# A change to a kernel

A Trainium2 kernel in Tile. Each change is traced through the code before it is run; then its result is given, and at the end why.

## The inputs

From the reference program:

~~~python
D_MODEL = 2048
BATCH = 1
SEQ = 256
DEPTH = 1
RWKV_HEAD_DIM = 64
RWKV_WIDTH = D_MODEL // 2
RWKV_HEADS = RWKV_WIDTH // RWKV_HEAD_DIM
DECAY_LORA = 64
ICLR_LORA = 64
GATE_LORA = 160
RWKV_GN_EPS = 64e-5
NSA_HEAD_DIM = 64
NSA_WIDTH = D_MODEL // 2
NSA_HEADS = NSA_WIDTH // NSA_HEAD_DIM
NSA_KV_HEADS = 4
NSA_GROUP = NSA_HEADS // NSA_KV_HEADS
NSA_KV_WIDTH = NSA_KV_HEADS * NSA_HEAD_DIM
CMP_BLOCK = 32
CMP_STRIDE = 16
SEL_BLOCK = 64
N_SEL = 8
WINDOW = 512
QUERY_BLOCK = 128
REL_BUCKETS = 32
REL_MAX_DIST = 128
D_FF = 4 * D_MODEL
NORM_EPS = 1e-6
NEG_INF = -1e30
FORCE_SCORE = 1e4
RWKV_COLS = 3 * RWKV_WIDTH + DECAY_LORA + ICLR_LORA + GATE_LORA
NSA_COLS = NSA_WIDTH + 6 * NSA_KV_WIDTH + 3 * NSA_HEADS
MERGE_COLS = 2 * D_MODEL
IN_COLS = RWKV_COLS + NSA_COLS + MERGE_COLS
kernel_name = 'rwkv7_nsa_hybrid_block'
_first_inputs = setup_inputs
~~~

The reference program's inputs, by name, type and shape:

~~~text
x: float32 [1, 256, 2048]
c: float32 [1, 2048]
w_ada: float32 [1, 2048, 12288]
b_ada: float32 [1, 12288]
norm1_g: float32 [1, 2048]
norm2_g: float32 [1, 2048]
w_in: float32 [1, 2048, 10064]
rwkv_mu: float32 [1, 3360]
rwkv_w0: float32 [1, 1024]
rwkv_w2: float32 [1, 64, 1024]
rwkv_a0: float32 [1, 1024]
rwkv_a2: float32 [1, 64, 1024]
rwkv_g2: float32 [1, 160, 1024]
rwkv_k_k: float32 [1, 1024]
rwkv_k_a: float32 [1, 1024]
rwkv_r_k: float32 [1, 16, 64]
rwkv_ln_w: float32 [1, 1024]
rwkv_ln_b: float32 [1, 1024]
cmp_pe_k: float32 [1, 32, 64]
cmp_w1_k: float32 [1, 2048, 64]
cmp_w2_k: float32 [1, 64, 64]
cmp_pe_v: float32 [1, 32, 64]
cmp_w1_v: float32 [1, 2048, 64]
cmp_w2_v: float32 [1, 64, 64]
q_norm_g: float32 [1, 64]
k_norm_g: float32 [1, 3, 64]
rel_bias: float32 [32, 16]
w_o_rwkv: float32 [1, 1024, 2048]
w_o_nsa: float32 [1, 1024, 2048]
w_out: float32 [1, 2048, 2048]
w_up: float32 [1, 2048, 8192]
w_down: float32 [1, 8192, 2048]
~~~

## The kernel

This version passes the check below. Parts that the changes do not touch are left out, as marked.

~~~python
import contextlib
import math
from contextlib import ExitStack
import numpy as np
import concourse.bass as bass
import concourse.tile as tile
from concourse import mybir
from concourse._compat import with_exitstack
FT = mybir.dt.float32
FR = mybir.dt.float32r
AF = mybir.ActivationFunctionType
OP = mybir.AluOpType
AX = mybir.AxisListType
T = 256
D = 2048
KC = 16
FF = 8192
NEG = -1e30
C1 = -0.5 * math.exp(-0.5)
P_BADA, P_N1, P_N2, P_MU, P_A0, P_KK, P_KA, P_RK, P_LNW, P_LNB = 0, 96, 112, 128, 155, 163, 171, 179, 187, 195
P_QG, P_KG0, P_KG1, P_KG2, P_PEK, P_PEV, NPRM = 203, 204, 205, 206, 207, 223, 239
C_ID, C_MSK, C_HS, C_ONE, C_BLK, C_CUM, C_SEL, NCST = 0, 128, 192, 224, 225, 353, 609, 737
@with_exitstack
def block_kernel(ctx, tc, a):
    nc = tc.nc
    bands = {}
    @contextlib.contextmanager
    def prio(base):
        old = tc.cur_priority
        tc.cur_priority = bands.get(base, base)
        yield
        bands[base] = tc.cur_priority
        tc.cur_priority = old
    def pool(name, bufs, space=None):
        kw = {"space": space} if space else {}
        return ctx.enter_context(tc.tile_pool(name=name, bufs=bufs, **kw))
    cst = pool("cst", 1)
    rawp = pool("raw", 4)
    whip = pool("whi", 3)
    wlop = pool("wlo", 3)
# ... lines 41 to 47 left out
    px = pool("px", 4, bass.MemoryType.PSUM)
    dr = pool("dr", 1, bass.MemoryType.DRAM)
    def B16(name, shape, dt=FT):
        return b16.tile(shape, dt, name=name, tag="b16")
    def B8(name, shape, dt=FT):
        return b8.tile(shape, dt, name=name, tag="b8")
    def RAW(name, shape):
        return rawp.tile(shape, FT, name=name, tag="raw")
    def T2(name, shape, dt=FT):
        return t2.tile(shape, dt, name=name, tag="t2")
    def ST(name, shape, dt=FT):
        return stp.tile(shape, dt, name=name, tag="st")
    def PX(name, shape=(128, 512)):
        return px.tile(list(shape), FT, name=name, tag="px")
    def PM(name, shape=(128, 512)):
        return pmm.tile(list(shape), FT, name=name, tag="pm")
    V, S, PE = nc.vector, nc.scalar, nc.tensor
    def act(out, in_, func, **kw):
        return S.activation(out, in_, func, **kw).ins
    def tt(out, x, y, op):
        return V.tensor_tensor(out, x, y, op=op).ins
    def stt(out, x, s, y, op0, op1):
        return V.scalar_tensor_tensor(out, x, s, y, op0=op0, op1=op1).ins
    def ts(out, x, s1, s2, op0, op1):
        V.tensor_scalar(out, x, s1, s2, op0=op0, op1=op1)
    def mm(out, l, r, start=True, stop=True):
        PE.matmul(out, l, r, start=start, stop=stop, skip_group_check=True)
    def mm3(out, lh, ll, rh, rl, start, stop):
        mm(out, lh, rh, start, False)
        mm(out, lh, rl, False, False)
        mm(out, ll, rh, False, stop)
    STREAM = 0
    MAIN = 1 << 20
    START = -(1 << 20)
    tc.cur_priority = START
    sb = sbp.tile([128, D], FT, name="sb", tag="sb")
    crow = B8("crow", [1, D])
    nc.sync.dma_start(crow, a["c"])
    one1 = cst.tile([1, 128], FT, name="one1")
    V.memset(one1, 1.0)
    xn = B16("xn", [128, KC, T])
    xT = a["xT"].rearrange("(k p) t -> p k t", p=128)
    for i in range(4):
        nc.sync.dma_start(xn[:, 4 * i:4 * i + 4], xT[:, 4 * i:4 * i + 4])
    cs = cst.tile([128, C_BLK], FT, name="cs")
    nc.scalar.dma_start(cs, a["consts"][:, 0:C_BLK])
    prm = cst.tile([128, NPRM], FT, name="prm")
    nc.scalar.dma_start(prm, a["params"])
    ident = cs[:, C_ID:C_ID + 128]
    one = cs[:, C_ONE:C_ONE + 1]
    ones = one.to_broadcast([128, 128])
    msk = cs[:, C_MSK:C_MSK + 64]
    eps = cst.tile([128, 3], FT, name="eps")
    for i, e in enumerate((0.0, 1e-6, 64e-5)):
        V.memset(eps[:, i:i + 1], e)
    modc = cst.tile([128, 96], FT, name="modc")
    am = cst.tile([128, 32], FT, name="am")
    pd = cst.tile([128, 64], FT, name="pd")
# ... lines 106 to 109 left out
    ts(kam, prm[:, P_KA:P_KA + 8], -0.5, 1.0, OP.mult, OP.add)
    ts(qg8, prm[:, P_QG:P_QG + 1], 0.125, None, OP.mult, OP.bypass)
    for i in range(4):
        ps = PM("cps")
        mm(ps, one1, crow[:, i * 512:i * 512 + 512])
        o = sb[:, i * 512:i * 512 + 512]
        lastt = act(o, ps, AF.Tanh, scale=0.5)
        stt(o, o, 1.0, ps, OP.add, OP.mult)
    hold = []
    def behind():
        i = hold.pop() if hold else None
        return tc.issue_after(i) if i else contextlib.nullcontext()
    def ada_dot(r, s, start, out):
        with behind():
            V.tensor_tensor_reduce(out=r, in0=r, in1=s, scale=0.5, scalar=start,
                                    op0=OP.mult, op1=OP.add, accum_out=out)
    apb = [B16("ap0", [128, 2, D]), B16("ap1", [128, 2, D])]
    apn = [0]
    SLOTS = 2
    def ada_long(e):
        n = apn[0] if apn[0] < 4 else apn[0] % SLOTS
        r = apb[n // 2][:, n % 2]
        apn[0] += 1
        nc.sync.dma_start(r, a["w_ada_t"][e * 128:(e + 1) * 128])
        ada_dot(r, sb, prm[:, P_BADA + e:P_BADA + e + 1], modc[:, e:e + 1])
    def ada(e):
        part = sm.tile([128, 1], FT, name="adap", tag="sm1")
        for h in range(2):
            r = RAW("ar", [128, 1024])
            nc.sync.dma_start(r, a["w_ada_t"][e * 128:(e + 1) * 128, h * 1024:(h + 1) * 1024])
            ada_dot(r, sb[:, h * 1024:(h + 1) * 1024], part if h else prm[:, P_BADA + e:P_BADA + e + 1],
                    modc[:, e:e + 1] if h else part)
    rounds = [(0, 2), (2, 2), (4, 4), (8, 4), (12, 4)]
    for j in range(rounds[0][1]):
        ada_long(j)
        ada_long(16 + j)
    def split(raw, hi, lo):
        S.copy(hi, raw)
        with behind():
            tt(lo, raw, hi.bitcast(FT), OP.subtract)
    csr = cst.tile([128, NCST - C_BLK], FR, name="csr")
    cst2 = T2("cst2", [128, NCST - C_BLK])
    nc.scalar.dma_start(cst2, a["consts"][:, C_BLK:NCST])
    S.copy(csr, cst2)
    blk, cum, sel = csr[:, 0:128], csr[:, 128:384], csr[:, 384:512]
    def head_sums(ps, jp, x):
        mm(ps[32 * jp:32 * jp + 32], cs[:, C_HS:C_HS + 32], x)
    def spread(ps, jp, r):
        for k in range(2):
            mm(ps, sel[32 * jp:32 * jp + 2], r[k][32 * jp:32 * jp + 2], k == 0, k == 1)
    def parts(name, x):
        n = x.shape[0]
        r = [T2(name, [n, 512], FR) for _ in range(2)]
        split(x, r[0], r[1])
        return r
    lastw = [None]
    def weights(segs, W):
        with prio(STREAM):
            r = RAW("wr", [128, 2, W])
            for src, c0, w in segs:
                lastw[0] = nc.sync.dma_start(r[:, :, c0:c0 + w], src.rearrange("(k p) c -> p k c", p=128)).ins
            hi = whip.tile([128, 2, W], FR, name="whi", tag="whi")
            lo = wlop.tile([128, 2, W], FR, name="wlo", tag="wlo")
            split(r, hi, lo)
        return hi, lo
    starting = [True]
    later = []
    pace = [0, 0]
    def next_ada(f=ada):
        pace[1] += pace[0]
        while later and pace[1] >= 1:
            pace[1] -= 1
            with prio(STREAM):
                f(later.pop(0))
    def proj(segs_of, W, ms, rhi, rlo, kps, evac, banks=None, first=True, last=True):
        nb = (len(ms) + 1) // 2
        ps = banks or [PM("pp") for _ in range(nb)]
        for i, kp in enumerate(kps):
            hi, lo = weights(segs_of(kp), W)
            next_ada(ada_long if starting[0] else ada)
            todo = [[(k, m) for m in range(len(ms))] for k in range(2)]
            if 0 and i == len(kps) - 1 and nb == 2:
                todo = [[(k, m) for k in range(2) for m in range(len(ms)) if m // 2 == b] for b in range(2)]
            for part in todo:
                for k, m in part:
                    (c0, cw), kc = ms[m], 2 * kp + k
                    o = ps[m // 2][0:cw, (m % 2) * 256:(m % 2) * 256 + 256]
                    mm3(o, hi[:, k, c0:c0 + cw], lo[:, k, c0:c0 + cw], rhi[:, kc], rlo[:, kc],
                        first and i == 0 and k == 0 and m % 2 == 0, last and i == len(kps) - 1 and k == 1)
                yield
        if evac:
            with prio(STREAM):
                for b in range(nb):
                    evac(b, ps[b])
    queue = []
    def fill(n=1):
        for _ in range(n):
            while queue:
                step = next(queue[0], fill)
                if step == "wait":
                    return
                if step is not fill:
                    break
                queue.pop(0)
    def run(g):
        for _ in g:
            pass
    pss = PX("pss", (128, 256))
    sqs = T2("sqs", [128, 2, T])
    act(sqs, xn[:, 0:2], AF.Square)
    for i in range(1, 8):
        sq = T2("sq", [128, 2, T])
        act(sq, xn[:, 2 * i:2 * i + 2], AF.Square)
        tt(sqs, sqs, sq, OP.add)
    for k in range(2):
        mm(pss, ones, sqs[:, k], k == 0, k == 1)
    def log_exp(behind):
        with contextlib.ExitStack() as es:
            for i in behind:
                es.enter_context(tc.issue_after(i))
            return S.preload_act_table_set("natural_log_exp_and_others").ins
    def rsqrt(out, x, scale, ep, tmp):
        e0 = {0.0: 0, 1e-6: 1, 64e-5: 2}[ep]
        act(out, x, AF.Ln, scale=scale, bias=eps[0:x.shape[0], e0:e0 + 1])
        act(out, out, AF.Exp, scale=-0.5)
        tt(tmp, out, out, OP.mult)
        stt(tmp, x, ep / scale, tmp, OP.add, OP.mult)
        stt(tmp, tmp, -0.5 * scale, out, OP.mult, OP.mult)
        stt(out, out, 1.5, tmp, OP.mult, OP.add)
    rs = T2("rs", [128, T])
    with tc.issue_after(log_exp([lastt])):
        rsqrt(rs, pss, 1.0 / D, 1e-6, T2("rst", [128, T]))
    hhi = B16("hhi", [128, KC, T], FR)
    hlo = B16("hlo", [128, KC, T], FR)
    def affine(t, x, scale, r, shift, hi, lo, last=[None]):
        stt(t, x, scale, r, OP.mult, OP.mult)
        i = act(hi, t, AF.Identity, bias=shift)
        last[0] = stt(lo, t, shift, hi.bitcast(FT), OP.add, OP.subtract)
        return i
    def modulate(j0, n, src):
        last = [None]
        for j in range(j0, j0 + n, 2):
            hf = T2("hf", [128, 2, T])
            for i in range(2):
                affine(hf[:, i], src[:, j + i], am[:, j + i:j + i + 1], rs, modc[:, j + i:j + i + 1], hhi[:, j + i], hlo[:, j + i], last)
        return last[0]
    w_in = a["w_in"]
    def wseg(cols):
        def of(kp):
            out, c = [], 0
            for c0, w in cols:
                out.append((w_in[kp * 256:(kp + 1) * 256, c0:c0 + w], c, w))
                c += w
            return out
        return of
    prk = B16("prk", [128, 2, 8, T])
    pq = B8("pq", [128, 8, T])
    spq = dr.tile([128, 8, T], FT, name="spq")
    pl = cst.tile([128, 3, T], FT, name="pl")
    pvp = [PX("pvp") for _ in range(4)]
    M4 = [(i * 128, 128) for i in range(4)]
    def acc_evac(dst, first, last):
        def f(b, ps):
            d, rows, store = dst(b)
            s = ps[0:rows, 0:d.shape[1] * 256].rearrange("p (m t) -> p m t", t=T)
            if first:
                S.copy(d, s)
            else:
                tt(d, d, s, OP.add)
            if last and store is not None:
                nc.gpsimd.dma_start(store, d)
        return f
    groups = [([(3072, 256), (5920, 64), (3328, 32)], 352, [(0, 128), (128, 128), (256, 96)],
               lambda b: (pl[:, 0:2], 128, None) if b == 0 else (pl[0:96, 2:3], 96, None), None)]
    for i in (2, 3):
        groups.append(([(i * 512, 512)], 512, M4,
                       lambda b, i=i: (prk[:, i // 2, (i % 2) * 4 + 2 * b:(i % 2) * 4 + 2 * b + 2], 128, None), None))
    for i in range(2):
        groups.append(([(2048 + i * 512, 512)], 512, M4, None, pvp[2 * i:2 * i + 2]))
    for i in range(2):
        groups.append(([(i * 512, 512)], 512, M4,
                       lambda b, i=i: (prk[:, i // 2, (i % 2) * 4 + 2 * b:(i % 2) * 4 + 2 * b + 2], 128, None), None))
    for i in range(2):
        def dst(b, i=i):
            m = slice(4 * i + 2 * b, 4 * i + 2 * b + 2)
            return pq[:, m], 128, spq[:, m]
        groups.append(([(3360 + i * 512, 512)], 512, M4, dst, None))
    tc.cur_priority = MAIN
    for r, (j0, n) in enumerate(rounds):
        first, last = r == 0, r == len(rounds) - 1
        with prio(START + (1 << 18)):
            stt(am[:, j0:j0 + n], modc[:, 16 + j0:16 + j0 + n], 1.0, prm[:, P_N1 + j0:P_N1 + j0 + n], OP.add, OP.mult)
            lasth = modulate(j0, n, xn)
            if first:
                hold.extend([lasth] * 0 + [None])
        if not last:
            later.extend(e for j in range(j0 + n, sum(rounds[r + 1])) for e in (j, 16 + j))
            pace[:] = [len(later) / (len(groups) * n // 2 - 1), 0]
        for cols, W, ms, dst, banks in groups:
            g = proj(wseg(cols), W, ms, hhi, hlo, range(j0 // 2, (j0 + n) // 2),
                     dst and acc_evac(dst, first, last), banks, first or banks is None, last or banks is None)
            if last and dst and cols[0][0] >= 3360 and W == 512:
                queue.append(g)
            else:
                run(g)
        assert not later
    starting[0] = False
    pace[:] = [0.36, 0]
    skv = dr.tile([128, 8, T], FT, name="skv")
    sv = dr.tile([128, 2, 512], FT, name="sv")
    sma = dr.tile([128, 16, T], FT, name="sma")
    smb = dr.tile([128, 16, T], FT, name="smb")
    def park(dst):
        def f(b, ps):
            s = ST("park", [128, 512])
            S.copy(s, ps)
            nc.gpsimd.dma_start(dst(b).rearrange("p m t -> p (m t)"), s)
        return f
    def values():
        psv = [PM("psv") for _ in range(2)]
        for kp in range(8):
            hi, lo = weights(wseg([(5152, 256), (5664, 256)])(kp), 512)
            for k in range(2):
                kc = 2 * kp + k
                for t in range(2):
                    tok = slice(t * 128, t * 128 + 128)
                    mm(psv[t], hhi[:, kc, tok], hi[:, k], kc == 0, False)
                    mm(psv[t], hhi[:, kc, tok], lo[:, k], False, False)
                    mm(psv[t], hlo[:, kc, tok], hi[:, k], False, kc == 15)
                yield
        with prio(STREAM):
            for t in range(2):
                park(lambda b: sv[:, b:b + 1])(t, psv[t])
    for i, cols in enumerate(([(4384, 512)], [(4896, 256), (5408, 256)])):
        queue.append(proj(wseg(cols), 512, M4, hhi, hlo, range(8), park(lambda b, i=i: skv[:, 4 * i + 2 * b:4 * i + 2 * b + 2])))
    queue.append(values())
    for c0, dst in ((5968, sma), (8016, smb)):
        for g in range(4):
            queue.append(proj(wseg([(c0 + g * 512, 512)]), 512, M4, hhi, hlo, range(8),
                              park(lambda b, g=g, dst=dst: dst[:, 4 * g + 2 * b:4 * g + 2 * b + 2])))
    later.extend(range(32, 80))
    pace[0] = 0.25
    tc.cur_priority = MAIN + (1 << 18)
    pr8, pk8 = prk[:, 0], prk[:, 1]
    pv = B8("pv", [128, 8, T])
    def shift_mix(p, col, rows=slice(0, 128)):
        q = T2("shq", [128, T])
        act(q[rows], p, AF.Copy, scale=one_mu[rows, col:col + 1])
        stt(q[rows, 1:T], p[:, 0:T - 1], prm[rows, P_MU + col:P_MU + col + 1], q[rows, 1:T], OP.mult, OP.add)
        return q
    q0 = shift_mix(pl[:, 0], 24)
    twa = T2("twa", [65, T])
    V.memset(twa[64:65], 1.0)
    act(twa[0:64], q0[0:64], AF.Tanh)
    S.copy(pl[64:128, 0], q0[64:128])
    q1 = shift_mix(pl[:, 1], 25)
    act(pl[:, 1], q1, AF.Tanh, scale=0.5)
    q2 = shift_mix(pl[64:96, 2], 26, slice(64, 96))
    act(pl[64:96, 2], q2[64:96], AF.Tanh, scale=0.5)
    ts(pl[:, 1], pl[:, 1], 0.5, 0.5, OP.mult, OP.add)
    ts(pl[64:96, 2], pl[64:96, 2], 0.5, 0.5, OP.mult, OP.add)
    def rev(x):
        return x.rearrange("p (u t) -> p u t", u=2)[:, :, ::-1]
    def fwd(x):
        return x.rearrange("p (u t) -> p u t", u=2)
    gt = T2("gt", [48, T])
    act(rev(gt), fwd(pl[0:48, 2]), AF.Tanh, scale=0.5)
    ps = PX("gnp")
    for t in range(2):
        PE.transpose(ps[:, t * 48:t * 48 + 48], gt[:, t * 128:t * 128 + 128], ident[0:48, 0:48])
    gn = sm.tile([128, 2, 16, 3], FT, name="gn", tag="gn", bufs=1)
    ts(gn.rearrange("p t h b -> p (t h b)"), ps[:, 0:96], 0.5, 0.5, OP.mult, OP.add)
    with prio(STREAM):
        w2a = RAW("w2a", [65, 1024])
        nc.sync.dma_start(w2a, a["w2a"])
    thh, thl = B8("thh", [128, 2, 1024], FR), B8("thl", [128, 2, 1024], FR)
    for j in range(8):
        i, h = j // 4, j % 4
        act(pv[:, j], pvp[j // 2][:, (j % 2) * T:(j % 2) * T + T], AF.Copy, scale=one_mu[:, 16 + j:17 + j])
        stt(pv[:, j, 1:T], pvp[j // 2][:, (j % 2) * T:(j % 2) * T + T - 1], prm[:, P_MU + 16 + j:P_MU + 17 + j],
            pv[:, j, 1:T], OP.mult, OP.add)
    fill(3)
    for t in range(2):
        for h in range(2):
            ps = PX("zps")
            mm(ps, twa[:, t * 128:t * 128 + 128], w2a[:, h * 512:h * 512 + 512])
            th, cols = T2("th", [128, 512]), slice(h * 512, h * 512 + 512)
            act(th, ps, AF.Tanh, scale=0.5)
            act(thh[:, t, cols], th, AF.Identity, bias=one)
            stt(thl[:, t, cols], th, 1.0, thh[:, t, cols].bitcast(FT), OP.add, OP.subtract)
    fill(2)
    AR = B16("AR", [128, 64, 2, 32])
    BK = B16("BK", [128, 64, 2, 32])
    for j in range(8):
        ps = PX("gps")
        for t in range(2):
            for k, x in enumerate((thh, thl)):
                mm(ps[:, t * 256:t * 256 + 256], x[:, t, j * 128:j * 128 + 128], cum, t == 0 and k == 0, k == 1)
        v5 = ps.rearrange("p (u v c s) -> p u v c s", u=2, v=2, s=32)
        for u in range(2):
            act(AR[:, j * 8 + 4 * u:j * 8 + 4 * u + 4].rearrange("p c v s -> p v c s"), v5[:, u], AF.Exp, scale=-C1)
            act(BK[:, j * 8 + 4 * u:j * 8 + 4 * u + 4, 0], v5[:, u, 1], AF.Exp, scale=C1)
        if j % 2:
            fill(1)
    dec = cst.tile([128, 64], FT, name="dec")
    V.reciprocal(dec, AR[:, :, 0, 0])
    pace[0] = 0.3
    kkn = B8("kkn", [128, 8, T])
    tha = B8("tha", [128, 8, T])
    with prio(STREAM):
        a2 = RAW("a2", [128, 1024])
        nc.sync.dma_start(a2[64:128], a["a2"])
    for j in range(8):
        S.copy(pk8[:, j], shift_mix(pk8[:, j], 8 + j))
    thas = []
    for jp in range(4):
        ps = PX("aps")
# ... lines 427 to 429 left out
        for i in range(2):
            j = 2 * jp + i
            thas.append(act(tha[:, j], ps[:, i * T:i * T + T], AF.Tanh, scale=0.5, bias=a0h[:, j:j + 1]))
        fill(2)
    le = log_exp(thas)
    ps = PX("kss")
# ... lines 436 to 448 left out
        ps = PX("knb")
# ... lines 450 to 459 left out
    def jc(x):
        return x.rearrange("p j (c s) -> p (j c) s", s=32)
# ... lines 462 to 484 left out
    lsc = dr.tile([128, 1024], FT, name="lsc")
    msc = dr.tile([128, 1024], FT, name="msc")
    def packed(t):
        return lambda c2: bass.AP(tensor=t.tensor, offset=t.offset + c2 * 1024, ap=[[32, 32], [2048, 64], [1, 32]])
# ... lines 489 to 497 left out
        ps = PX("bps")
# ... lines 499 to 514 left out
    UV = B16("UV", [128, 8, 4, 128])
# ... lines 516 to 526 left out
        ps = PX("xps")
# ... lines 528 to 538 left out
        ps = PX("bkp")
# ... lines 540 to 553 left out
    def query_tile(jp):
        x = ST("qx", [128, 2, T])
        nc.scalar.dma_start(x, spq[:, 2 * jp:2 * jp + 2])
        return x
    def query_norms():
        ps = PX("qp")
        for jp in range(4):
            sq = T2("qs", [128, 512])
            act(sq, query_tile(jp).rearrange("p a t -> p (a t)"), AF.Square)
            head_sums(ps, jp, sq)
        r = T2("qr", [128, 512])
        rsqrt(r, ps, 1.0 / 64, 1e-6, T2("qt", [128, 512]))
        qr.extend(parts("qrp", r))
    def queries(jp):
        x, ps = query_tile(jp), PX("qb")
        spread(ps, jp, qr)
        for i in range(2):
            stt(rev(qn[:, 2 * jp + i]), fwd(x[:, i]), qg8, fwd(ps[:, i * T:i * T + T]), OP.mult, OP.mult)
    yn = B8("yn", [128, 2, 1024])
    def group_norm(t):
        y3 = yn[:, t].rearrange("p (h n) -> p h n", n=64)
        st = sm.tile([128, 3, 16], FT, name="gst", tag="gst", bufs=2)
        V.tensor_reduce(st[:, 0], y3, axis=AX.X, op=OP.add)
        ts(st[:, 0], st[:, 0], 1.0 / 64, None, OP.mult, OP.bypass)
        tt(y3, y3, st[:, 0][:, :, None].to_broadcast([128, 16, 64]), OP.subtract)
        for h in range(2):
            sq = T2("gsq", [128, 8, 64])
            act(sq, y3[:, 8 * h:8 * h + 8], AF.Square)
            V.tensor_reduce(st[:, 1, 8 * h:8 * h + 8], sq, axis=AX.X, op=OP.add)
        rsqrt(st[:, 0], st[:, 1], 1.0 / 64, 64e-5, st[:, 2])
        tt(y3, y3, st[:, 0][:, :, None].to_broadcast([128, 16, 64]), OP.mult)
# ... lines 585 to 592 left out
        def urows(hh):
            return UV[b0:b0 + 32, :, q, hh * 64:hh * 64 + 64]
# ... lines 595 to 647 left out
        elif c in (3, 5):
# ... lines 649 to 651 left out
    rb = sm.tile([32, 16], FT, name="rb", tag="rb", bufs=1)
# ... lines 653 to 655 left out
    ps = PX("fps")
# ... lines 657 to 660 left out
    fsc = dr.tile([16, 384], FT, name="fsc")
# ... lines 662 to 669 left out
    kc = kvb[:, 0:2048].rearrange("p (g b t) -> p g b t", g=4, b=2)
# ... lines 671 to 677 left out
        ps, pg = PX("ytp"), PX("gtp")
# ... lines 679 to 706 left out
    ps = PX("kp")
# ... lines 708 to 715 left out
        ps = PX("kb")
        spread(ps, b, r)
        at = P_KG1 + b
        stt(kr[:, 4 + 2 * b:6 + 2 * b], kr[:, 4 + 2 * b:6 + 2 * b], prm[:, at:at + 1], ps.rearrange("p (a t) -> p a t", a=2),
            OP.mult, OP.mult)
    for src in range(2):
        for dst in range(2):
            o = kc[dst * 64:dst * 64 + 64, src:4:2].rearrange("p g b t -> p b g t")
            i = kr[src * 64:src * 64 + 64, 4:8].rearrange("p (b g) t -> p b g t", b=2)
            for b in range(2):
                S.copy(o[:, b], i[:, b])
    def segs(w, c0, n=512):
        return lambda kp: [(w[kp * 256:(kp + 1) * 256, c0:c0 + n], 0, n)]
    gates = []
    def gate(src, b0):
        s = ST("gate", [128, 2, T])
        nc.gpsimd.dma_start(s, src[:, b0:b0 + 2])
        gates.append(act(s, s, AF.Tanh, scale=0.5))
        return s
    mixes = []
    for g in range(4):
        def ev(b, ps, g=g):
            m = 4 * g + 2 * b
            s = gate(sma, m)
            if not mixes:
                mixes.append(B16("mix", [128, KC, T]))
            stt(mixes[0][:, m:m + 2], s, 1.0, ps.rearrange("p (m t) -> p m t", m=2), OP.add, OP.mult)
        queue.append(proj(segs(a["w_o_rwkv"], g * 512), 512, M4, oa[:, 0], oa[:, 1], range(4), ev))
    w1 = B8("w1", [128, 2, 16, 64])
    for i, n in enumerate(("w1k", "w1v")):
        nc.scalar.dma_start(w1[:, i], a[n].rearrange("(l p) c -> p l c", p=128))
    w2 = sm.tile([128, 64], FT, name="w2", tag="w2", bufs=1)
    nc.scalar.dma_start(w2[0:64], a["w2k"])
    nc.scalar.dma_start(w2[64:128], a["w2v"])
    ps = PX("c1p")
    for kv in range(2):
        for l in range(16):
            mm(ps[0:60, kv * 64:kv * 64 + 64], x3[:, kv, l], w1[:, kv, l], kv == 0 and l == 0, l == 15)
    fill(1)
    u = T2("cu", [60, 128])
    S.copy(u, ps[0:60, 0:128])
    u2 = T2("cu2", [60, 128])
    tt(u2, u, u, OP.mult)
    ts(u2, u2, 0.044715, 1.0, OP.mult, OP.add)
    tt(u2, u2, u, OP.mult)
    gelu = act(u2, u2, AF.Tanh, scale=math.sqrt(2 / math.pi))
    stt(u2, u2, 1.0, u, OP.add, OP.mult)
    fill(4)
    ps = PX("c2p")
    PE.transpose(ps[:, 0:60], u2, ident[0:60, 0:60])
    ut = T2("cut", [128, 60])
    act(ut, ps[:, 0:60], AF.Copy, scale=0.5)
    fill(1)
    ps, ps2 = PX("c3p"), PX("c4p")
# ... lines 770 to 772 left out
    kss = sm.tile([60, 1], FT, name="kss", tag="kss", bufs=1)
    act(kcn, ps[0:60, 0:64], AF.Square, accum_out=kss)
    kr1 = sm.tile([60, 2], FT, name="kr1", tag="kr1", bufs=1)
    with tc.issue_after(log_exp([gelu])):
        rsqrt(kr1[:, 0:1], kss, 1.0 / 64, 1e-6, kr1[:, 1:2])
    ts(kcn, ps[0:60, 0:64], kr1[:, 0:1], None, OP.mult, OP.bypass)
    vcn = T2("vcn", [60, 64])
    S.copy(vcn, ps2[0:60, 0:64])
    fill(4)
    ps = PX("c5p")
    PE.transpose(ps[0:64, 0:60], kcn, ident[0:60, 0:60])
    kcb = sm.tile([128, 4, 32], FT, name="kcb", tag="kcb", bufs=1)
    V.memset(kcb, 0.0)
    ts(kcb[0:64, :, 0:15], ps[0:64, 0:60].rearrange("p (g n) -> p g n", g=4), prm[0:64, P_KG0:P_KG0 + 1], None, OP.mult, OP.bypass)
    V.tensor_copy(kcb[64:128, :, 16:31], kcb[0:64, :, 0:15])
    vsc = dr.tile([60, 64], FT, name="vsc")
    nc.scalar.dma_start(vsc, vcn)
    vcb = sm.tile([128, 2, 2, 64], FT, name="vcb", tag="vcb", bufs=1)
# ... lines 791 to 799 left out
    ps = PX("scp")
    for t in range(2):
        for j in range(8):
            mm(ps[:, t * 256 + j * 32:t * 256 + j * 32 + 32], qn[:, j, t * 128:t * 128 + 128],
               kcb[:, j // 2], t == 0 and j == 0, True)
    fill(1)
    pc3 = pc.rearrange("p u h n -> p (u h) n")
    bc3 = bc.rearrange("p u h n -> p (u h) n")
    tt(pc3, ps.rearrange("p (a n) -> p a n", n=16), bc3, OP.add)
    cm = sm.tile([128, 2, 32], FT, name="cm", tag="cm", bufs=1)
    V.tensor_reduce(cm[:, 0], pc3, axis=AX.X, op=OP.max)
    tt(pc3, pc3, cm[:, 0][:, :, None].to_broadcast([128, 32, 16]), OP.subtract)
    act(pc3, pc3, AF.Exp)
    V.tensor_reduce(cm[:, 1], pc3, axis=AX.X, op=OP.add)
    V.reciprocal(cm[:, 1], cm[:, 1])
    tt(cm[:, 1].rearrange("p (u h) -> p u h", u=2), cm[:, 1].rearrange("p (u h) -> p u h", u=2), gn[:, :, :, 0], OP.mult)
    stt(pc3, bc3, -1e29, pc3, OP.is_gt, OP.mult)
    tt(pc3, pc3, cm[:, 1][:, :, None].to_broadcast([128, 32, 16]), OP.mult)
    fill(4)
    ps = PX("pct")
    for i in range(4):
        PE.transpose(ps[:, i * 128:i * 128 + 128], kvb[:, 3584 + i * 128:3584 + i * 128 + 128], ident)
    pcT = T2("pcT", [128, 2, 2, 128])
    S.copy(pcT.rearrange("p u f t -> p (u f t)"), ps)
    obh = B8("obh", [128, 8, T], FR)
    obl = B8("obl", [128, 8, T], FR)
    units = [(j, t) for j in range(8) for t in range(2)]
    po = {}
    def softmax(j, t):
        nk = 128 * (t + 1)
        out = []
        for hh in range(2):
            h, r0 = 2 * j + hh, hh * 64
            ps = PX("sps")
            sv_ = ps[:, 0:2 * nk].rearrange("p (b s) -> p b s", b=2)
            mm(sv_, qn[r0:r0 + 64, j, t * 128:t * 128 + 128], kc[r0:r0 + 64, j // 2, :, 0:nk])
            p = T2("p", [128, 2, 256])
            st = sm.tile([128, 2, 2], FT, name="st", tag="sst", bufs=4)
            for b in range(2):
                V.tensor_tensor_reduce(out=p[:, b, 0:nk], in0=sv_[:, b], in1=hk[:, h, 256 - nk:256], scale=-1.0,
                                       scalar=3e38, op0=OP.add, op1=OP.min, accum_out=st[:, 0, b:b + 1])
            for b in range(2):
                act(p[:, b, 0:nk], p[:, b, 0:nk], AF.Exp, scale=-1.0, bias=st[:, 0, b:b + 1], accum_out=st[:, 1, b:b + 1])
            V.reciprocal(st[:, 1], st[:, 1])
            tt(st[:, 1], st[:, 1], gn[:, t, h, 1:3], OP.mult)
            for b in range(2):
                ts(p[:, b, 0:nk], p[:, b, 0:nk], st[:, 1, b:b + 1], None, OP.mult, OP.bypass)
            out.append(p)
        return out
    def turn(t, ps_):
        out = []
        nb = 2 * (t + 1)
        for hh in range(2):
            pt = PX("ptp")
            for i in range(nb):
                b, s = i // (t + 1), i % (t + 1)
                PE.transpose(pt[:, i * 128:i * 128 + 128], ps_[hh][:, b, s * 128:s * 128 + 128], ident)
            pT = T2("pT", [128, 4, 128])
            S.copy(pT[:, 0:nb].rearrange("p i n -> p (i n)"), pt[:, 0:nb * 128])
            out.append(pT)
        return out
    def values_of(j, t, pT):
# ... lines 862 to 865 left out
        for i in range(2 * (t + 1)):
            b, s = i // (t + 1), i % (t + 1)
            for hh in range(2):
                mm(o[hh], vs[:, s, b * 256 + g * 64:b * 256 + g * 64 + 64], pT[hh][:, i], t == 0 and i == 0, False)
        q0 = 32 * (j % 4)
        for hh in range(2):
            mm(o[hh], vcb[q0:q0 + 32, j // 4, hh], pcT[q0:q0 + 32, t, j // 4], False, True)
        if t == 1:
            S.copy(fwd(obh[:, j]), rev(po[j][:, 0:256]))
            tt(fwd(obl[:, j]), rev(po[j][:, 0:256]), fwd(obh[:, j].bitcast(FT)), OP.subtract)
    heads = [0]
    mxs = []
    def y_b(g):
        def ev(b, ps):
            m = 4 * g + 2 * b
            s = gate(smb, m)
            if not mxs:
                mxs.extend((B16("mxh", [128, KC, T], FR), B16("mxl", [128, KC, T], FR)))
            mix = mixes[0]
            stt(s, s, 1.0, ps.rearrange("p (m t) -> p m t", m=2), OP.add, OP.mult)
            tt(mix[:, m:m + 2], mix[:, m:m + 2], s, OP.add)
            split(mix[:, m:m + 2], mxs[0][:, m:m + 2], mxs[1][:, m:m + 2])
        return proj(segs(a["w_o_nsa"], g * 512), 512, M4, obh, obl, range(4), ev)
    def y_b_pair():
        gs = [y_b(0), y_b(1)]
        for kp in range(4):
            while heads[0] < 2 * kp + 2:
                yield "wait"
            for g in gs:
                for _ in range(2):
                    next(g)
                    yield
        for g in gs:
            run(g)
    queue.append(y_b_pair())
    pace[0] = 0.3
    last = None
    for u in units + [None]:
        cur = u and (u, softmax(*u))
        fill(1)
        if last:
            (j, t), ps_ = last
            pT = turn(t, ps_)
            fill(1)
            values_of(j, t, pT)
            heads[0] = j + t
        last = cur
    pace[0] = 0.31
    fill(10 ** 6)
    for g in range(2, 4):
        run(y_b(g))
    g1h = sm.tile([128, 16], FT, name="g1h", tag="g1h", bufs=1)
    ts(g1h, modc[:, 32:48], 0.5, None, OP.mult, OP.bypass)
    xm = [B8("xma", [128, 8, T]), B8("xmb", [128, 8, T])]
    sqa = T2("sqa", [128, 2, T])
    lastsq = [None]
    for g in range(4):
        def ev(b, ps, g=g):
            m = 4 * g + 2 * b
            xr = ST("xr", [128, 2, T])
            nc.gpsimd.dma_start(xr, xT[:, m:m + 2])
            o = xm[m // 8][:, m % 8:m % 8 + 2]
            for i in range(2):
                stt(o[:, i], ps[:, i * T:i * T + T], g1h[:, m + i:m + i + 1], xr[:, i], OP.mult, OP.add)
            if m == 0:
                act(sqa, o, AF.Square)
            else:
                s = ST("sq2", [128, 2, T])
                act(s, o, AF.Square)
                lastsq[0] = tt(sqa, sqa, s, OP.add)
        run(proj(segs(a["w_out"], g * 512), 512, M4, mxs[0], mxs[1], range(8), ev))
    le = log_exp(gates)
    ps = PX("ss2")
    for i in range(2):
        mm(ps[:, 0:T], ones, sqa[:, i], i == 0, i == 1)
    rs2 = T2("rs2", [128, T])
    with tc.issue_after(le):
        rsqrt(rs2, ps[:, 0:T], 1.0 / D, 1e-6, T2("rst2", [128, T]))
    am2 = sm.tile([128, 16], FT, name="am2", tag="am2", bufs=1)
    stt(am2, modc[:, 64:80], 1.0, prm[:, P_N2:P_N2 + 16], OP.add, OP.mult)
    h2h = B16("h2h", [128, KC, T], FR)
    h2l = B16("h2l", [128, KC, T], FR)
    lows = []
    for j in range(16):
        if j % 2 == 0:
            hf = T2("hf2", [128, 2, T])
        low = [None]
        with tc.issue_after(lows[j - 2]) if j >= 2 else contextlib.nullcontext():
            lasth = affine(hf[:, j % 2], xm[j // 8][:, j % 8], am2[:, j:j + 1], rs2, modc[:, 48 + j:49 + j], h2h[:, j], h2l[:, j], low)
        lows.append(low[0])
    assert not later
    later.extend(range(80, 96))
    hold.extend([lastsq[0]] * 3 + [None])
    pace[:] = [1 / 6, 0]
    us = [B16("u%d" % i, [128, KC, T]) for i in range(4)]
    for g in range(16):
        def ev(b, ps, g=g):
            m = 4 * g + 2 * b
            p3 = ps.rearrange("p (m t) -> p m t", m=2)
            r = T2("relu", [128, 2, T])
            act(r, p3, AF.Relu)
            tt(us[m // 16][:, m % 16:m % 16 + 2], r, r, OP.mult)
        run(proj(segs(a["w_up"], g * 512), 512, M4, h2h, h2l, range(8), ev))
    xn2 = [B8("xn2a", [128, D]), B8("xn2b", [128, D])]
    for t in range(2):
        for q in range(4):
            ps = PX("xtp")
            for i in range(4):
                m = 4 * q + i
                PE.transpose(ps[:, i * 128:i * 128 + 128], xm[m // 8][:, m % 8, t * 128:t * 128 + 128], ident)
            with tc.issue_after(lasth):
                S.copy(xn2[t][:, q * 512:q * 512 + 512], ps)
    g2r = B8("g2r", [128, D])
    sg2 = dr.tile([16, 128], FT, name="sg2")
    nc.gpsimd.dma_start(sg2.rearrange("e p -> p e"), modc[:, 80:96])
    nc.gpsimd.dma_start(g2r, bass.AP(tensor=sg2.tensor, offset=sg2.offset, ap=[[0, 128], [1, D]]))
    acc = [[PM("da") for _ in range(4)], [PX("db") for _ in range(4)]]
    for kp in range(32):
        uc = us[kp // 8][:, 2 * kp % 16:2 * kp % 16 + 2]
        uh = T2("uh", [128, 2, T], FR)
        ul = T2("ul", [128, 2, T], FR)
        split(uc, uh, ul)
        for k, h in ([(0, 0), (0, 1), (1, 0), (1, 1)] if kp < 31 else [(0, 0), (1, 0), (0, 1), (1, 1)]):
                kc = 2 * kp + k
                with prio(STREAM):
                    r = RAW("wd", [128, 1024])
                    nc.sync.dma_start(r, a["w_down"][kc * 128:kc * 128 + 128, h * 1024:h * 1024 + 1024])
                    wh = whip.tile([128, 1024], FR, name="wdh", tag="whi")
                    wl = wlop.tile([128, 1024], FR, name="wdl", tag="wlo")
                    split(r, wh, wl)
                jobs = [(t, c, l, w) for t in range(2) for l, w in ((uh, wh), (uh, wl), (ul, wh)) for c in range(2)]
                if kc == 63:
                    jobs.sort(key=lambda j: j[:2])
                for t, c, l, w in jobs:
                    mm(acc[t][2 * h + c], l[:, k, t * 128:t * 128 + 128], w[:, c * 512:c * 512 + 512],
                       kc == 0 and l is uh and w is wh, kc == 63 and l is ul)
    for h in range(2):
        for t, c in ((0, 2 * h), (0, 2 * h + 1), (1, 2 * h), (1, 2 * h + 1)):
            o = T2("o", [128, 512])
            sl = slice(c * 512, c * 512 + 512)
            tt(o, acc[t][c], g2r[:, sl], OP.mult)
            (V if c % 2 else nc.gpsimd).tensor_tensor(o, o, xn2[t][:, sl], op=OP.add)
            nc.sync.dma_start(a["out"][t * 128:t * 128 + 128, sl], o)
def _bucket(rel):
    n = np.maximum(rel, 0)
    nf = np.maximum(n, 16).astype(np.float32)
    large = 16 + (np.log(nf / np.float32(16)) / np.float32(math.log(128 / 16)) * np.float32(16)).astype(np.int32)
    return np.where(n < 16, n, np.minimum(large, 31))
def _consts():
    c = np.zeros((128, NCST), np.float32)
    i = np.arange(128)
# ... lines 1017 to 1021 left out
    same = i[:, None] // 32 == i[None, :] // 32
# ... lines 1023 to 1029 left out
def _pack(inp):
    g = {k: v[0] if k != "rel_bias" else v for k, v in inp.items()}
    p = np.zeros((128, NPRM), np.float32)
    def cols(at, v):
        v = v.reshape(-1, 128)
        p[:, at:at + v.shape[0]] = v.T
    cols(P_BADA, g["b_ada"])
    cols(P_N1, g["norm1_g"])
    cols(P_N2, g["norm2_g"])
    cols(P_MU, g["rwkv_mu"][:3328])
    p[64:96, P_MU + 26] = g["rwkv_mu"][3328:]
    for at, k in ((P_A0, "rwkv_a0"), (P_KK, "rwkv_k_k"), (P_KA, "rwkv_k_a"), (P_LNW, "rwkv_ln_w"), (P_LNB, "rwkv_ln_b")):
        cols(at, g[k])
    cols(P_RK, g["rwkv_r_k"].reshape(-1))
    for at, v in ((P_QG, g["q_norm_g"]), (P_KG0, g["k_norm_g"][0]), (P_KG1, g["k_norm_g"][1]), (P_KG2, g["k_norm_g"][2])):
        p[:, at] = np.concatenate([v, v])
    for at, k in ((P_PEK, "cmp_pe_k"), (P_PEV, "cmp_pe_v")):
        p[:, at:at + 16] = g[k].reshape(16, 2, 64).transpose(1, 2, 0).reshape(128, 16)
    c, onehot = _consts()
    out = {
        "xT": g["x"].T, "c": g["c"], "w_ada_t": g["w_ada"].T, "w_in": g["w_in"], "params": p, "consts": c,
        "onehot": onehot, "w2a": np.concatenate([g["rwkv_w2"], g["rwkv_w0"][None]]), "a2": g["rwkv_a2"],
        "g2": g["rwkv_g2"], "w1k": g["cmp_w1_k"], "w2k": g["cmp_w2_k"], "w1v": g["cmp_w1_v"], "w2v": g["cmp_w2_v"],
        "rel_bias": g["rel_bias"], "w_o_rwkv": g["w_o_rwkv"], "w_o_nsa": g["w_o_nsa"], "w_out": g["w_out"],
        "w_up": g["w_up"], "w_down": g["w_down"],
    }
    return {k: np.ascontiguousarray(v) for k, v in out.items()}
def kernel(**inputs):
    import concourse.bacc as _bacc
    from concourse.bass_utils import run_bass_kernel_spmd as _run
    nc = _bacc.Bacc("TRN2", target_bir_lowering=False, num_devices=1)
    arrays = _pack({k: np.asarray(v) for k, v in inputs.items()})
    args = {
        k: nc.dram_tensor("in_" + k, v.shape, mybir.dt.from_np(v.dtype), kind="ExternalInput").ap()
        for k, v in arrays.items()
    }
    args["out"] = nc.dram_tensor("out_0", (T, D), FT, kind="ExternalOutput").ap()
    with tile.TileContext(nc, schedule_with_timeline_sim=False) as tc:
        block_kernel(tc, args)
    r = _run(nc, [{"in_" + k: v for k, v in arrays.items()}], core_ids=[0])
    return r.results[0]["out_0"].reshape(1, T, D)
~~~

## The check

Each version is built for the chip and then run in the instruction-level simulator with its race detector on. The run must end, and the outputs must be finite and agree with the reference within bounds. A version can fail by a data race, a semaphore race, a deadlock, NaN or inf, wrong values, a read of memory that it has not written, or a refusal by the build. The simulator fills memory that was never written with NaN and refuses most reads of bytes that still belong to an earlier tile. Tile gives a tile its slot at its first write; tiles of one tag take their slots in the order in which the code first writes them, while other ready work may be reordered; a deadlock over slots is found when the kernel is built.

## Change 1, to the kernel above

~~~diff
--- before.py
+++ after.py
@@ -1064,7 +1064,7 @@
         for k, v in arrays.items()
     }
     args["out"] = nc.dram_tensor("out_0", (T, D), FT, kind="ExternalOutput").ap()
-    with tile.TileContext(nc, schedule_with_timeline_sim=False) as tc:
+    with tile.TileContext(nc, linearize=True) as tc:
         block_kernel(tc, args)
     r = _run(nc, [{"in_" + k: v for k, v in arrays.items()}], core_ids=[0])
     return r.results[0]["out_0"].reshape(1, T, D)
~~~

### Trace

1. The diff has one hunk, in `kernel()`. `tile.TileContext(nc, schedule_with_timeline_sim=False)` becomes `tile.TileContext(nc, linearize=True)`. It drops one scheduler option, leaving its default, and adds another. No shape, tag, index, operand, engine or DRAM tensor changes; the affected matter is the order of every instruction, and with it slot turnover in every pool.

2. Meaning of the new argument. The name says that traced instructions form one line, each after the one written before it. The Trainium skill does not say how the flag is implemented. The question is therefore whether the body can run in written order. Two things in it rely on reordering: `prio(STREAM)` blocks, which pull weight loads forward, and tiles whose slot frees only through later-written code.

3. Ordering edges. Does any `tc.issue_after(i)` name an instruction written later? `lastt` is set in the `cps` loop before `log_exp([lastt])`; `thas` is filled before `log_exp(thas)`; `gelu` precedes `log_exp([gelu])`; `gates` and `lows[j - 2]` are already in their lists. `hold` receives `lastsq[0]` after the `w_out` loop. All these edges point backwards, so written order satisfies them.

4. SBUF rings of the weights. `raw` has 4 slots, `whi` 3, `wlo` 3. One `weights` call writes `wr`, `whi`, `wlo`, splits, and its matmuls follow before the next call of that generator; `ada` uses two `ar` tiles, each read immediately. At `w2a`, one raw slot stays held across `fill(3)`, leaving three to rotate. Written order fits here.

5. PSUM ring `px`: `px = pool("px", 4, bass.MemoryType.PSUM)`, every tile with tag "px", so 4 slots. First tile: `pss`, written by the `ones` matmuls and last read in `rsqrt(rs, pss, ...)`, all before the groups run. Its slot is free by then.

6. Next are `pvp = [PX("pvp") for _ in range(4)]`. Groups with columns 2048 and 2560 pass `banks = pvp[0:2]` and `pvp[2:4]`, and `dst` None. In `proj`, `ps = banks or ...`, so round 0 writes `pvp[0]` to `pvp[3]` and takes slots for all four. For these groups `dst and acc_evac(...)` is None, so `if evac:` copies nothing out. Rounds 1 to 4 accumulate into the same tiles; the fifth passes `last` true. After the rounds all four px slots hold live sums.

7. When are those sums last read? In the later loop `for j in range(8)`: `act(pv[:, j], pvp[j // 2]...)` and the `stt` after it. j = 0, 1 read `pvp[0]`; j = 2, 3 `pvp[1]`; j = 6, 7 `pvp[3]`. The earliest release, of `pvp[0]`, depends on the `stt` at j = 1.

8. Is a px tile first written between steps 6 and 7? After `gt`: `ps = PX("gnp")`, then `PE.transpose(ps[:, t * 48:t * 48 + 48], ...)` for t = 0, 1. This stands before `w2a`, `thh`, `thl` and the `pv` loop. It is the sixth px tile: `pss` released, four `pvp` live, none free. Its first write must wait for the release of `pvp[0]`.

9. In the earlier version the loop's `act` and `stt` need only `pvp`, `one_mu`, `prm` and `pv`, nothing from `gnp` or `gn`. The scheduler can therefore put them ahead of the blocked transpose, and the slot frees. Under linear order the `stt` at j = 1 must come after the transpose, while the transpose needs the slot which that `stt` frees. The cycle is transpose, `ts(gn...)`, `act`/`stt` on `pvp[0]`, release of `pvp[0]`, transpose. No other instruction breaks it, since no px slot has another owner.

10. Could `gnp` avoid taking a px slot? `PX` always passes `tag="px"`, and one [128, 512] fp32 tile is 2 KiB, a full bank; packing two into one slot is impossible. Could `pvp` be freed earlier? No printed line between the rounds and the loop reads or evacuates it, and releases follow all accessors.

11. Remaining places, briefly. The `acc` tiles in `px` are first written after the `xtp` copies are written, so they fit in written order. A race or a value change has no source in the hunk: operands are identical and a stricter order only adds edges. Left-out lines, such as 106 to 109, do not lie between the px writes of steps 6 to 8.

12. Weighing: the px cycle is certain if linear order means written order, and it is met at build time while slots are allocated. The residual doubt is whether the flag instead chains the already scheduled order, which would leave the reordering intact. Forecast: a deadlock over the px slots at `gnp`.

Verdict before the run: it deadlocks (chance of passing: 10 in 100).

### Result

The version deadlocked.

~~~text
DeadlockException: Deadlock detected!
Tile gnp_2475 (needed by I-2476, InstMatmult from kernel.py::379) is waiting for a slot of tag 'px' of pool 'px' (bufs=4); all of that tag's slots are held by pvp_190, pvp_191, pvp_192, pvp_193.
If the tiles on a line above must be live at the same time, raise bufs= for their tag or give some of them another tag.
  line 1067, in kernel: with tile.TileContext(nc, linearize=True) as tc:
~~~

## Trying a fix

Steps 6 to 9 already found this fault. The message's `gnp_2475` is the tile of `ps = PX("gnp")`, and `pvp_190` to `pvp_193` are the four `pvp` sums holding all of `bufs=4`. `linearize=True` set it off. The repair must give the gate transposes a bank that is free in written order.

~~~diff
--- before.py
+++ after.py
@@ -375,5 +375,5 @@
     gt = T2("gt", [48, T])
     act(rev(gt), fwd(pl[0:48, 2]), AF.Tanh, scale=0.5)
-    ps = PX("gnp")
+    ps = PM("gnp")
     for t in range(2):
         PE.transpose(ps[:, t * 48:t * 48 + 48], gt[:, t * 128:t * 128 + 128], ident[0:48, 0:48])
~~~

Every `PM` tile of the rounds is evacuated before `gnp`, and the queued generators have not started, so tag "pm" has a free slot. `ts(gn...)` reads the tile at once, before `fill(3)` asks for banks. The shape is unchanged and no PSUM is added. The px tile that follows, `zps`, comes after the `pv` loop. The risk is a second deadlock in px, b16 or t2 that this one hid, perhaps in left-out lines; the printed order shows none. Chance of passing: 70 in 100.

The patched version passed the check.

The run confirms that written order completes once `gnp` uses tag "pm", though the patched version was not run on a chip. The patch cures the fault, keeps `linearize=True`, and shows that no second deadlock lay behind. It gives up one "pm" bank until `ts(gn...)` has read it. Moving the transposes and that `ts` below the `pv` loop is another place to mend, untested. Left-out lines also use px tiles later on; that these fit in written order is known from the passing run alone.

## Why change 1 failed

The deciding rule: in written order, a tile can take a slot of a full tag only if the last use of some holder is written before that tile's first write. It comes from the code's order and the deadlock; that the flag chains the instructions as written is inferred from its name and the runs. Before the change the free scheduler protected these lines, since the `pv` readers need nothing from the gate transposes and could be placed ahead of them.

On a chip. The build stops while the instructions are being ordered, so no program exists and nothing reaches a chip.

The trace in hindsight. The cause named was the real one, and steps 6 to 9 decided it. The deadlock speaks against the doubt of step 12: an already reordered schedule, merely chained, would have kept the `pvp` readers ahead. Step 2 rested on the flag's name, a guess that the runs bear out. It was wrong that the `prio(STREAM)` blocks rely on reordering to run: the patched version keeps them under `linearize=True` and passed. Step 11's view that the later `acc` tiles fit in written order now holds too, for the patched version built and passed with `linearize=True` kept.

To carry over. When a change forces instructions into written order, check for each full pool tag whether the last use of at least one live tile is written before the next tile of that tag is first written.
